# A change to a kernel

A Trainium2 kernel in Tile. Each change is traced through the code before it is run; then its result is given, and at the end why.

## The inputs

From the reference program:

~~~python
D_MODEL = 1024
BATCH = 1
SEQ = 1024
DEPTH = 1
CONV_WIDTH = D_MODEL
CONV_K = 3
HEAD_DIM = 64
N_Q_HEADS = 8
N_KV_HEADS = 2
GQA_GROUP = N_Q_HEADS // N_KV_HEADS
WINDOW = 128
BLOCK = WINDOW
ROPE_THETA = 10000.0
Q_WIDTH = N_Q_HEADS * HEAD_DIM
KV_WIDTH = N_KV_HEADS * HEAD_DIM
D_FF = 2816
FFN_CONV_K = 3
EPS = 1e-5
IN_SIZES = (CONV_WIDTH, CONV_WIDTH, CONV_WIDTH, Q_WIDTH, KV_WIDTH, KV_WIDTH, D_MODEL, D_MODEL)
IN_WIDTH = sum(IN_SIZES)
IN_SPLITS = tuple(int(c) for c in np.cumsum(IN_SIZES)[:-1])
kernel_name = "hybrid_shortconv_swa_sinks_convffn"
_drawn_inputs = setup_inputs
def setup_inputs(seed: int = 0) -> dict:
    key = jax.random.key(seed)
    ks = jax.random.split(key, 20)
    f32 = jnp.float32
    def nrm(k, shape, scale):
        return jax.random.normal(k, shape, f32) * scale
    x = jax.random.normal(ks[0], (BATCH, SEQ, D_MODEL), f32)
    positions = jnp.broadcast_to(jnp.arange(SEQ, dtype=jnp.int32), (BATCH, SEQ))
    return {
        "x": x,
        "positions": positions,
        "norm_mix_w": 1.0 + nrm(ks[1], (DEPTH, D_MODEL), 0.02),
        "w_in": nrm(ks[2], (DEPTH, D_MODEL, IN_WIDTH), D_MODEL ** -0.5),
        "b_in": nrm(ks[3], (DEPTH, IN_WIDTH), 0.02),
        "conv_mix_w": nrm(ks[4], (DEPTH, CONV_K, CONV_WIDTH), CONV_K ** -0.5),
        "w_conv_out": nrm(ks[5], (DEPTH, CONV_WIDTH, D_MODEL), CONV_WIDTH ** -0.5),
        "w_attn_out": nrm(ks[6], (DEPTH, Q_WIDTH, D_MODEL), Q_WIDTH ** -0.5),
        "b_attn_out": nrm(ks[7], (DEPTH, D_MODEL), 0.02),
        "sinks": nrm(ks[8], (DEPTH, N_Q_HEADS), 1.0),
        "w_mix_out": nrm(ks[9], (DEPTH, D_MODEL, D_MODEL), D_MODEL ** -0.5),
        "norm_ffn_w": 1.0 + nrm(ks[10], (DEPTH, D_MODEL), 0.02),
        "w_ffn_up": nrm(ks[11], (DEPTH, D_MODEL, 2 * D_FF), D_MODEL ** -0.5),
        "ffn_conv_w": nrm(ks[12], (DEPTH, FFN_CONV_K, D_FF), FFN_CONV_K ** -0.5),
        "ffn_conv_b": nrm(ks[13], (DEPTH, D_FF), 0.02),
        "w_ffn_down": nrm(ks[14], (DEPTH, D_FF, D_MODEL), D_FF ** -0.5),
        "norm_final_w": 1.0 + nrm(ks[15], (D_MODEL,), 0.02),
    }
def setup_inputs(seed=0):
    import zlib
    import numpy as np
    out = dict(_drawn_inputs(seed))
    spreads = {}
    factors = {'norm_mix_w': 2.783,
     'b_attn_out': 44.096,
     'sinks': 64.0,
     'norm_ffn_w': 12.652,
     'ffn_conv_b': 17.574,
     'norm_final_w': 8.172,
     'b_in': 3.464}
    for name, (base, spread) in spreads.items():
        noise = np.random.default_rng([zlib.crc32(name.encode()), seed]).standard_normal(out[name].shape)
        drawn = base * np.exp(spread * noise) if base else spread * noise
        out[name] = __import__('jax').numpy.asarray(drawn.astype(out[name].dtype))
    for name, factor in factors.items():
        out[name] = (out[name] * factor).astype(out[name].dtype)
    return out
~~~

## The kernel

This version passes the check below.

~~~python
from contextlib import ExitStack
import numpy as np
import concourse.bass as bass
import concourse.tile as tile
from concourse import mybir
from concourse._compat import with_exitstack
F32 = mybir.dt.float32
F32R = mybir.dt.float32r
I32 = mybir.dt.int32
AF = mybir.ActivationFunctionType
ALU = mybir.AluOpType
P = 128
D = 1024
T = 1024
KC = D // P
NT = T // P
DFF = 2816
NF = DFF // P
NG = NF // 2
HD = 64
WIN = 128
EPS = 1e-5
N_ACT = 16
N_TMP = 2
N_WARM = (16, 2, 5)
SCALE = HD ** -0.5
MAGIC = 12582912.0
TWO_PI = 6.283185307179586
NEG = -3.0e38
COL_BIN = 0
COL_CW = COL_BIN + 46
COL_BAO = COL_CW + 24
COL_FW = COL_BAO + 8
COL_FB = COL_FW + 3 * NF
COL_SINK = COL_FB + NF
N_COL = COL_SINK + 8
CST_ID = 0
CST_FREQ = 128
CST_MASK = CST_FREQ + 32
N_CST = CST_MASK + 512
U_Q, U_K, U_V = 0, 4, 5
U_C, U_X, U_B = 6, 14, 22
U_GC, U_GA = 30, 38
def pieces_of_inv_two_pi(n):
    from fractions import Fraction
    rest = 1 / (2 * Fraction(314159265358979323846264338327950288419716939937510, 10 ** 50))
    out = []
    for _ in range(n):
        e = 0
        while rest * Fraction(2) ** e < 2 ** 11:
            e += 1
        k = int(rest * Fraction(2) ** e)
        out.append(float(Fraction(k) / Fraction(2) ** e))
        rest -= Fraction(k) / Fraction(2) ** e
    return out
@with_exitstack
def hybrid_kernel(ctx, tc, x, pos, cst, pcol, norms, w_in, w_ao, w_co, w_mix, w_up, w_down, out):
    nc = tc.nc
    const = ctx.enter_context(tc.tile_pool(name="const", bufs=1))
    small = ctx.enter_context(tc.tile_pool(name="small", bufs=3))
    actp = ctx.enter_context(tc.tile_pool(name="actp", bufs=N_ACT))
    tmpp = ctx.enter_context(tc.tile_pool(name="tmpp", bufs=N_TMP))
    rawp = ctx.enter_context(tc.tile_pool(name="rawp", bufs=2))
    dram = ctx.enter_context(tc.tile_pool(name="dram", bufs=1, space=bass.MemoryType.DRAM))
    psum = tc.alloc_tile_pool(name="psum", bufs=4, space=bass.MemoryType.PSUM)
    midp = tc.alloc_tile_pool(name="midp", bufs=2)
    wp = tc.alloc_tile_pool(name="wp", bufs=3)
    edge = ctx.enter_context(tc.tile_pool(name="edge", bufs=1, side="right"))
    edge.tile([P, 744], F32, name="edge")
    big = tc.alloc_tile_pool(name="big", bufs=1, side="right")
    def act(name, dt=F32, shape=(P, T)):
        return actp.tile(list(shape), dt, name=name, tag="act")
    def tmp(name, dt=F32, shape=(P, T)):
        return tmpp.tile(list(shape), dt, name=name, tag="tmp")
    def mid(name, dt=F32, shape=(P, 4, T)):
        return midp.tile(list(shape), dt, name=name, tag="mid")
    def ps(name, shape=(P, T)):
        return psum.tile(list(shape), F32, name=name, tag="mm")
    cst_sb = const.tile([P, N_CST], F32, name="cst_sb")
    pcol_sb = const.tile([P, N_COL], F32, name="pcol_sb")
    ident = cst_sb[:, CST_ID:CST_ID + P]
    masks = [cst_sb[:, CST_MASK + 256 * i:CST_MASK + 256 * (i + 1)] for i in range(2)]
    eps = const.tile([P, 1], F32, name="eps")
    def pc(i):
        return pcol_sb[:, i:i + 1]
    def norm_weights(i):
        wb = act(f"nw{i}")
        tc.keep_in_program_order(nc.scalar.dma_start(wb, norms[i:i + 1, :].broadcast_to([P, D])))
        return wb
    def load_unit(src, name):
        raw = rawp.tile([P, 1024], F32, name=f"raw_{name}", tag="raw")
        nc.sync.dma_start(raw, src)
        return raw
    def split_unit(raw, name, spare=False, eng=None):
        if spare:
            hi, lo = act(f"wh_{name}", F32R), act(f"wl_{name}", F32R)
        else:
            hl = wp.tile([P, 2, 1024], F32R, name=f"w_{name}", tag="w")
            hi, lo = hl[:, 0], hl[:, 1]
        split(raw, hi, lo, eng)
        return hi, lo
    def unit(src, name, spare=False):
        return split_unit(load_unit(src, name), name, spare)
    def split(src, hi, lo, eng=None):
        first = nc.scalar.copy(hi, src)
        (eng or nc.vector).tensor_sub(lo, src, hi.bitcast(F32))
        return first
    def mm3(dst, ah, al, bh, bl, first, last):
        nc.tensor.matmul(dst, ah, bh, start=first, stop=False)
        nc.tensor.matmul(dst, ah, bl, start=False, stop=False)
        nc.tensor.matmul(dst, al, bh, start=False, stop=last)
    def rstd_of(sums, name):
        st = small.tile([P, 6], F32, name=f"st_{name}", tag="st")
        if len(sums) > 1:
            nc.vector.tensor_add(st[:, 0:1], sums[0], sums[1])
            sums = [st[:, 0:1]]
        nc.scalar.activation(st[:, 2:3], sums[0], AF.Sqrt, bias=eps, scale=1.0 / D)
        nc.vector.tensor_scalar(st[:, 1:2], sums[0], 1.0 / D, EPS, op0=ALU.mult, op1=ALU.add)
        nc.vector.reciprocal(st[:, 3:4], st[:, 2:3])
        nc.vector.scalar_tensor_tensor(st[:, 4:5], st[:, 3:4], st[:, 1:2], st[:, 3:4], op0=ALU.mult, op1=ALU.mult)
        nc.vector.tensor_scalar(st[:, 4:5], st[:, 4:5], -0.5, 1.5, op0=ALU.mult, op1=ALU.add)
        nc.vector.tensor_mul(st[:, 5:6], st[:, 3:4], st[:, 4:5])
        return st[:, 5:6]
    def square_sum(xt, junk, name):
        ss = small.tile([P, 1], F32, name=f"ss_{name}", tag="ss", bufs=4)
        nc.scalar.activation(junk, xt, AF.Square, accum_out=ss)
        return ss
    def norm_rows(xt, wb, name, alloc=act):
        y = alloc(f"y_{name}")
        r = rstd_of([square_sum(xt, y, name)], name)
        nc.vector.scalar_tensor_tensor(y, xt, r, wb, op0=ALU.mult, op1=ALU.mult)
        return y
    turned = {}
    def norm_cols(y, u, t, name, step=None):
        if step is not True:
            tp = turned[name] = ps(f"tp_{name}", (P, KC, P))
            for kc in range(KC):
                nc.tensor.transpose(tp[:, kc], y[:, kc * P:(kc + 1) * P], ident)
        if step is not False:
            cols = slice(t * P, (t + 1) * P)
            split(turned[name], u[:, 0, :, cols], u[:, 1, :, cols])
    def gemm_part(acc, w, u, cols, kcs=range(KC)):
        for kc in kcs:
            f = slice(kc * P, (kc + 1) * P)
            mm3(acc[:, cols], w[0][:, f], w[1][:, f], u[:, 0, kc, cols], u[:, 1, kc, cols], kc == 0, kc == KC - 1)
    halves = [slice(h * 512, (h + 1) * 512) for h in range(2)]
    def gemm_feat(w, u, name):
        acc = ps(f"ps_{name}")
        for cols in halves:
            gemm_part(acc, w, u, cols)
        return acc
    def rope_angles():
        v = nc.vector
        c = pieces_of_inv_two_pi(5)
        rt = mid("rt")
        cost, sint = [rt[:, i].rearrange("p (t a b f) -> p t a b f", t=NT, a=2, b=2) for i in range(2)]
        ang, rr, f, acc, a1, ri = [rt[:, 2 + i // 4, (i % 4) * 256:(i % 4 + 1) * 256].rearrange("p (t f) -> p t f", t=NT) for i in range(6)]
        a1r, ri, a2 = a1.bitcast(F32R), ri.bitcast(I32), ang
        yield v.tensor_copy(posf, posi)
        yield v.tensor_mul(ang, posf.unsqueeze(2).broadcast_to([P, NT, 32]),
                           cst_sb[:, CST_FREQ:CST_FREQ + 32].unsqueeze(1).broadcast_to([P, NT, 32]))
        yield v.tensor_copy(a1r, ang)
        yield v.tensor_sub(ang, ang, a1)
        yield v.tensor_scalar_mul(f, a1, c[0])
        yield v.tensor_copy(ri, f)
        yield v.tensor_copy(rr, ri)
        yield v.tensor_sub(acc, f, rr)
        v = nc.gpsimd
        for a, ci in ((a2, c[0]), (a1, c[1]), (a2, c[1]), (a1, c[2])):
            yield v.tensor_scalar_mul(f, a, ci)
            yield v.tensor_scalar_add(rr, f, MAGIC)
            yield v.tensor_scalar_sub(rr, rr, MAGIC)
            yield v.tensor_sub(f, f, rr)
            yield v.tensor_add(acc, acc, f)
        v = nc.vector
        for a, ci in ((a2, c[2]), (a1, c[3]), (a2, c[3]), (a1, c[4])):
            yield v.scalar_tensor_tensor(acc, a, ci, acc, op0=ALU.mult, op1=ALU.add)
        yield v.tensor_scalar_add(f, acc, MAGIC)
        yield v.tensor_scalar_sub(f, f, MAGIC)
        yield v.tensor_sub(ang, acc, f)
        yield v.tensor_scalar_add(acc, acc, 0.25)
        yield v.tensor_scalar_add(f, acc, MAGIC)
        yield v.tensor_scalar_sub(f, f, MAGIC)
        yield v.tensor_sub(rr, acc, f)
        for i in range(2):
            for dst, src, sign in ((cost, rr, 1), (sint, ang, 2 * i - 1)):
                nc.scalar.activation(dst[:, :, :, i], src.unsqueeze(2).broadcast_to([P, NT, 2, 32]), AF.Sin, scale=sign * TWO_PI)
        tables.extend([cost, sint])
    def turn_on(n=99):
        for _ in zip(range(n), angles):
            pass
    def rope_table(src, name):
        tp = ps(f"tp_{name}", (P, NT, P))
        for t in range(NT):
            nc.tensor.transpose(tp[:, t], src[:, t].rearrange("p a b f -> p (a b f)"), ident)
        dst = act(name)
        nc.scalar.copy(dst, tp.rearrange("p t q -> p (t q)"))
        return dst
    posi = const.tile([P, NT], I32, name="posi")
    warm = const.tile([P, 1], F32, name="warm")
    posf = const.tile([P, NT], F32, name="posf")
    u = big.tile([P, 2, KC, T], F32R, name="u1", tag="u")
    tables = []
    angles = rope_angles()
    xts, ys, early, ps_early = {}, {}, {}, {}
    zero = const.tile([P, 512], mybir.dt.bfloat16, name="zero")
    def keep_warm(n):
        z = ps("warm_up", (P, 512))
        for _ in range(n):
            nc.tensor.matmul(z, zero[:, :P], zero, start=True, stop=True)
    def load_x(t):
        xts[t] = act(f"x_{t}")
        nc.sync.dma_start(xts[t], x[t * P:(t + 1) * P, :])
    def rows_of(t):
        ys[t] = norm_rows(xts[t], wb, f"a{t}")
    def cols_of(t, step=None):
        norm_cols(ys[t], u, t, f"a{t}", step)
    def part(name, qt):
        if qt == 0:
            ps_early[name] = ps(f"ps_{name}")
        cols = slice(qt * 256, (qt + 1) * 256)
        for a, b in ((0, 0), (1, 0), (0, 1)):
            for kc in range(KC):
                f = slice(kc * P, (kc + 1) * P)
                nc.tensor.matmul(ps_early[name][:, cols], early[name][a][:, f], u[:, b, kc, cols],
                                 start=(a + b + kc) == 0, stop=b == 1 and kc == KC - 1)
    with tc.manual_schedule(engines={mybir.EngineType.PE, mybir.EngineType.Activation, mybir.EngineType.DVE, mybir.EngineType.SP, mybir.EngineType.Pool}):
        nc.vector.memset(eps, EPS)
        nc.scalar.activation(warm, eps, AF.Sqrt)
        nc.gpsimd.memset(zero, 0.0)
        keep_warm(N_WARM[0])
        load_x(0)
        nc.scalar.dma_start(posi, pos)
        nc.scalar.dma_start(cst_sb[:, CST_FREQ:CST_MASK], cst[:, CST_FREQ:CST_MASK])
        wb = act("nw0")
        nc.sync.dma_start(wb, norms[0:1, :].broadcast_to([P, D]))
        load_x(1)
        nc.sync.dma_start(cst_sb[:, :CST_FREQ], cst[:, :CST_FREQ])
        raw_k = load_unit(w_in[U_K], "k")
        load_x(2)
        load_x(3)
        raw_q0 = load_unit(w_in[U_Q], "q0")
        load_x(4)
        turn_on(2)
        rows_of(0)
        turn_on(1)
        rows_of(1)
        cols_of(0, False)
        keep_warm(N_WARM[1])
        cols_of(0, True)
        early["k"] = split_unit(raw_k, "k", eng=nc.gpsimd)
        turn_on(5)
        cols_of(1)
        keep_warm(N_WARM[2])
        raw_q1 = load_unit(w_in[U_Q + 1], "q1")
        load_x(5)
        load_x(6)
        load_x(7)
        nc.sync.dma_start(pcol_sb, pcol)
        nc.sync.dma_start(cst_sb[:, CST_MASK:], cst[:, CST_MASK:])
        rows_of(2)
        turn_on(20)
        early["q0"] = split_unit(raw_q0, "q0")
        rows_of(3)
        part("k", 0)
        cols_of(2)
        early["q1"] = split_unit(raw_q1, "q1")
        rows_of(4)
        part("q0", 0)
        cols_of(3)
        rows_of(5)
        part("q1", 0)
        part("k", 1)
        cols_of(4)
        rows_of(6)
        part("q0", 1)
        cols_of(5)
        rows_of(7)
        turn_on(4)
        part("q1", 1)
        part("k", 2)
        cols_of(6)
        turn_on(7)
        part("q0", 2)
        cols_of(7)
        turn_on()
        part("q1", 2)
        part("k", 3)
        table_cos = rope_table(tables[0], "cos")
        w_q2 = unit(w_in[U_Q + 2], "q2")
        part("q0", 3)
        table_sin = rope_table(tables[1], "sin")
        part("q1", 3)
    def rope_load(acc, col, name):
        r, sw = act(f"r_{name}"), act(f"sw_{name}")
        nc.scalar.activation(r, acc, AF.Identity, bias=pc(col))
        for b in range(4):
            o = b ^ 1
            nc.gpsimd.dma_start(sw[b * 32:(b + 1) * 32], r[o * 32:(o + 1) * 32])
        return r, sw, name
    def rope(part):
        r, sw, name = part
        q = tmp(f"q_{name}")
        nc.vector.tensor_mul(q, r, cos)
        nc.vector.tensor_mul(sw, sw, sin)
        nc.vector.tensor_add(q, q, sw)
        return q
    own = [slice(0, HD), slice(HD, P)]
    other = [own[1], own[0]]
    qs = [mid(f"qs{g}", F32R) for g in range(2)]
    ks = [act(f"ks{g}", F32R) for g in range(2)]
    kl = act("kl", F32R)
    def rope_keys(part):
        k = rope(part)
        for g in range(2):
            split(k[own[g]], ks[g][own[g]], kl[own[g]])
        for g in range(2):
            nc.vector.tensor_copy(ks[g][other[g]], ks[g][own[g]].bitcast(F32))
    def rope_queries(part, c):
        q = rope(part)
        for g in range(2):
            split(q[own[g]], qs[g][own[g], c], qs[g][other[g], c])
    turn = {"k": rope_load(ps_early["k"], COL_BIN + U_K, "k")}
    for i in range(2):
        turn[i] = rope_load(ps_early[f"q{i}"], COL_BIN + U_Q + i, f"q{i}")
    cos, sin = table_cos, table_sin
    ps_q2 = gemm_feat(w_q2, u, "q2")
    rope_keys(turn["k"])
    turn[2] = rope_load(ps_q2, COL_BIN + U_Q + 2, "q2")
    for i in range(2):
        rope_queries(turn[i], i)
    turn[3] = rope_load(gemm_feat(unit(w_in[U_Q + 3], "q3"), u, "q3"), COL_BIN + U_Q + 3, "q3")
    for i in range(2, 4):
        rope_queries(turn[i], i)
    pv = gemm_feat(unit(w_in[U_V], "v"), u, "v")
    vraw = act("vraw")
    nc.scalar.activation(vraw, pv, AF.Identity, bias=pc(COL_BIN + U_V))
    steps = [(n, g) for n in range(NT) for g in range(2)]
    fillers = [(U_GA + j, act) for j in range(8)] + [(U_C, tmp), (U_X, None)]
    filled = [None] * len(fillers)
    w_fill, ps_fill = {}, {}
    def fill_split(f, raw):
        w_fill[f] = split_unit(raw, f"fill{f}")
    def fill_part(f, h, kcs):
        if h == 0 and kcs[0] == 0:
            ps_fill[f] = ps(f"ps_fill{f}")
        gemm_part(ps_fill[f], w_fill[f], u, halves[h], kcs)
    def fill_evict(f):
        col, alloc = fillers[f]
        filled[f] = alloc(f"fill{f}")
        return nc.scalar.activation(filled[f], ps_fill[f], AF.Identity, bias=pc(COL_BIN + col))
    class Step:
        def __init__(self, i):
            self.n, self.g = steps[i]
            self.name = f"{self.n}{self.g}"
            self.queries = slice(self.n * P, (self.n + 1) * P)
        def scores(self):
            rows, g = own[self.g], self.g
            w0 = max(0, self.n - 1) * P
            kc = slice(w0, w0 + 256)
            self.s = ps(f"s{self.name}", (P, 4, 256))
            for c in range(4):
                nc.tensor.matmul(self.s[:, c], qs[g][:, c, self.queries], ks[g][:, kc], start=True, stop=False)
                nc.tensor.matmul(self.s[:, c], qs[g][rows, c, self.queries], kl[rows, kc], start=False, stop=True)
        def maxima(self):
            self.p = tmp(f"p{self.name}", F32, (P, 4, 256))
            self.st = st = small.tile([P, 5, 4], F32, name=f"sm{self.name}", tag="sm")
            for c in range(4):
                nc.vector.tensor_tensor_reduce(
                    out=self.p[:, c], in0=self.s[:, c], in1=masks[0 if self.n == 0 else 1], scale=SCALE,
                    scalar=pc(COL_SINK + 4 * self.g + c), op0=ALU.add, op1=ALU.max, accum_out=st[:, 0, c:c + 1])
            nc.vector.tensor_scalar_mul(st[:, 1], st[:, 0], -1.0)
            nc.vector.tensor_add(st[:, 3], st[:, 1], pcol_sb[:, COL_SINK + 4 * self.g:COL_SINK + 4 * self.g + 4])
        def exps(self):
            p, st = self.p, self.st
            for c in range(4):
                nc.scalar.activation(p[:, c], p[:, c], AF.Exp, bias=st[:, 1, c:c + 1], accum_out=st[:, 2, c:c + 1])
            nc.scalar.activation(st[:, 4], st[:, 3], AF.Exp)
        def norms(self):
            p, st = self.p, self.st
            nc.vector.tensor_add(st[:, 2], st[:, 2], st[:, 4])
            nc.vector.reciprocal(st[:, 3], st[:, 2])
            nc.vector.tensor_mul(p, p, st[:, 3].unsqueeze(2).broadcast_to([P, 4, 256]))
        def turn(self):
            self.pt = pt = ps(f"pt{self.name}", (P, 2, 4, P))
            for k2 in range(2):
                for c in range(4):
                    nc.tensor.transpose(pt[:, k2, c], self.p[:, c, k2 * P:(k2 + 1) * P], ident)
        def split(self):
            self.hl = [act(f"p{x}{self.name}", F32R, (P, 2, 4, P)) for x in "hl"]
            split(self.pt, *self.hl)
        def values(self):
            n0 = max(0, self.n - 1)
            self.o = ps(f"o{self.name}", (P, 4, P))
            for i in range(4):
                nc.tensor.matmul(self.o, vs[self.g][:, n0 + i // 2], self.hl[i % 2][:, i // 2], start=i == 0, stop=i == 3)
        def rest(self):
            self.os = act(f"os{self.name}", F32, (P, 4, P))
            r = other[self.g]
            return nc.scalar.copy(self.os[r], self.o[r])
        def total(self):
            r = own[self.g]
            nc.vector.tensor_add(self.os[r], self.o[r], self.os[other[self.g]])
        def store(self):
            r = own[self.g]
            return split(self.os[r], qs[0][r, :, self.queries], qs[1][r, :, self.queries])
    for f in range(2):
        fill_split(f, load_unit(w_in[U_GA + f], f"fill{f}"))
    fill_part(0, 0, range(KC))
    fill_part(0, 1, range(KC))
    tv = ps("tv", (P, NT, P))
    for t in range(NT):
        nc.tensor.transpose(tv[:, t], vraw[:, t * P:(t + 1) * P], ident)
    vs = [act(f"vs{g}", F32R, (P, NT, P)) for g in range(2)]
    for g in range(2):
        split(tv[:, :, own[g]], vs[g][:, :, own[g]], vs[g][:, :, other[g]])
    tc.keep_in_program_order(nc.scalar.activation(warm, eps, AF.Exp))
    raws = {}
    with tc.manual_schedule(engines={mybir.EngineType.PE, mybir.EngineType.Activation, mybir.EngineType.DVE}):
        st = [Step(i) for i in range(len(steps))]
        fill_part(1, 0, range(KC))
        st[0].scores()
        fill_evict(0)
        st[0].maxima()
        fill_part(1, 1, range(KC))
        st[0].exps()
        st[0].norms()
        fill_split(2, load_unit(w_in[U_GA + 2], "fill2"))
        for i, step in enumerate(st):
            nxt = st[i + 1] if i + 1 < len(st) else None
            prev = st[i - 1] if i else None
            f, h = 2 + i // 2, i % 2
            if h == 0 and f + 1 < len(fillers):
                raws[f + 1] = load_unit(w_in[fillers[f + 1][0]], f"fill{f + 1}")
            if nxt:
                nxt.scores()
            if h == 0:
                fill_evict(f - 1)
            if prev:
                prev.rest()
            step.turn()
            if nxt:
                nxt.maxima()
            if prev:
                prev.total()
            step.split()
            if nxt:
                nxt.exps()
            fill_part(f, h, range(KC))
            if nxt is st[-1]:
                nxt.norms()
            if prev:
                prev.store()
            if nxt and nxt is not st[-1]:
                nxt.norms()
            if f + 1 in raws and h == 1:
                fill_split(f + 1, raws[f + 1])
            if i == len(st) - 3:
                raw_ao = [load_unit(w_ao[q], f"ao{q}") for q in range(2)]
            if i == len(st) - 1:
                wa = [split_unit(raw_ao[0], "ao0")]
            step.values()
        st[-1].rest()
        st[-1].total()
        after_attention = st[-1].store().ins
        wa.append(split_unit(raw_ao[1], "ao1"))
    gas = filled[:8]
    def conv_c(i):
        c = tmp(f"c{i}")
        nc.scalar.activation(c, gemm_feat(unit(w_in[U_C + i], f"c{i}"), u, f"c{i}"), AF.Identity, bias=pc(COL_BIN + U_C + i))
        return c
    def conv_x(i, c, px=None):
        if px is None:
            px = gemm_feat(unit(w_in[U_X + i], f"x{i}"), u, f"x{i}")
        nc.vector.scalar_tensor_tensor(c, px, pc(COL_BIN + U_X + i), c, op0=ALU.add, op1=ALU.mult)
        t = tmp(f"cv{i}")
        nc.vector.tensor_scalar_mul(t, c, pc(COL_CW + 2 * 8 + i))
        nc.vector.scalar_tensor_tensor(t[:, 1:], c[:, :-1], pc(COL_CW + 8 + i), t[:, 1:], op0=ALU.mult, op1=ALU.add)
        nc.vector.scalar_tensor_tensor(t[:, 2:], c[:, :-2], pc(COL_CW + i), t[:, 2:], op0=ALU.mult, op1=ALU.add)
        return t
    def conv_b(i, t, z):
        pb = gemm_feat(unit(w_in[U_B + i], f"b{i}"), u, f"b{i}")
        nc.vector.scalar_tensor_tensor(t, pb, pc(COL_BIN + U_B + i), t, op0=ALU.add, op1=ALU.mult)
        split(t, z[:, i % 2, 0], z[:, i % 2, 1])
    t_0 = conv_x(0, filled[8], ps_fill[9])
    ms = gas
    for q in range(4):
        if q > 1:
            wa.append(unit(w_ao[q], f"ao{q}"))
        for jj in range(2):
            j = 2 * q + jj
            with tc.issue_after(after_attention):
                nc.scalar.activation(gas[j], gas[j], AF.Sigmoid)
            ya = ps(f"ya{j}")
            for cols in halves:
                for c in range(4):
                    f = slice((jj * 4 + c) * P, (jj * 4 + c + 1) * P)
                    mm3(ya[:, cols], wa[q][0][:, f], wa[q][1][:, f], qs[0][:, c, cols], qs[1][:, c, cols], c == 0, c == 3)
            nc.vector.scalar_tensor_tensor(ms[j], ya, pc(COL_BAO + j), gas[j], op0=ALU.add, op1=ALU.mult)
    ycs = [None] * 8
    zs = [None] * 4
    def conv_out(gr, hc):
        wc = unit(w_co[gr, hc], f"co{gr}{hc}")
        z = zs[gr]
        for jj in range(4):
            j = 4 * hc + jj
            yp = ps(f"yp{gr}{j}")
            for cols in halves:
                for k2 in range(2):
                    f = slice(k2 * 512 + jj * P, k2 * 512 + (jj + 1) * P)
                    mm3(yp[:, cols], wc[0][:, f], wc[1][:, f], z[:, k2, 0, cols], z[:, k2, 1, cols], k2 == 0, k2 == 1)
            if gr == 0:
                ycs[j] = act(f"yc{j}")
                nc.vector.tensor_copy(ycs[j], yp)
            else:
                nc.vector.tensor_add(ycs[j], yp, ycs[j])
    for gr in range(4):
        z = zs[gr] = mid(f"z{gr}", F32R, (P, 2, 2, T))
        if gr == 0:
            t = t_0
        else:
            c = conv_c(2 * gr)
            conv_out(gr - 1, 0)
            t = conv_x(2 * gr, c)
            conv_out(gr - 1, 1)
        conv_b(2 * gr, t, z)
        c = conv_c(2 * gr + 1)
        t = conv_x(2 * gr + 1, c)
        conv_b(2 * gr + 1, t, z)
    merged = []
    def gate_conv(j):
        gs = tmp(f"gc{j}")
        nc.scalar.activation(gs, gemm_feat(unit(w_in[U_GC + j], f"gc{j}"), u, f"gc{j}"), AF.Sigmoid, bias=pc(COL_BIN + U_GC + j))
        return gs
    def merge(j, gs):
        nc.vector.tensor_mul(gs, gs, ycs[j])
        nc.vector.tensor_add(gs, gs, ms[j])
        hi, lo = act(f"mh{j}", F32R), act(f"ml{j}", F32R)
        split(gs, hi, lo)
        merged.append((hi, lo))
    def token_tile(pairs, wts, t, name):
        yp = ps(f"{name}_{t}")
        tok = slice(t * P, (t + 1) * P)
        for hc in range(2):
            dst = yp[:, hc * 512:(hc + 1) * 512]
            for k, (hi, lo) in enumerate(pairs):
                wh, wl = wts[k // 2][hc]
                f = slice((k % 2) * 512, (k % 2 + 1) * 512)
                mm3(dst, hi[:, tok], lo[:, tok], wh[:, f], wl[:, f], k == 0, k == len(pairs) - 1)
        return yp
    def token_weights(w, gr, name, spare=False):
        return [unit(w[gr, hc], f"{name}{gr}{hc}", spare) for hc in range(2)]
    x1 = [None] * NT
    def add_first(t, yp):
        if t % 4 == 0:
            x1m = mid(f"x1_{t // 4}")
            for i in range(4):
                x1[t + i] = x1m[:, i]
        xr = tmp(f"xr{t}")
        tc.keep_in_program_order(nc.sync.dma_start(xr, x[t * P:(t + 1) * P, :]))
        nc.vector.tensor_add(x1[t], yp, xr)
    def add_next(t, yp):
        nc.vector.tensor_add(x1[t], yp, x1[t])
    def token_group(pairs, w, gr, name, add):
        wts = [token_weights(w, gr, name)]
        for t in range(NT):
            add(t, token_tile(pairs, wts, t, f"{name}p{gr}"))
    gs = gate_conv(0)
    conv_out(3, 0)
    gs1 = gate_conv(1)
    conv_out(3, 1)
    merge(0, gs)
    merge(1, gs1)
    for j in range(2, 4):
        merge(j, gate_conv(j))
    token_group(merged[0:2], w_mix, 0, "mx", add_first)
    for j in range(4, 6):
        merge(j, gate_conv(j))
    for j in range(6, 8):
        merge(j, gate_conv(j))
    tc.keep_in_program_order(nc.scalar.activation(warm, eps, AF.Sqrt))
    token_group(merged[2:4], w_mix, 1, "mx", add_next)
    wb = norm_weights(1)
    big.release()
    blka = tc.alloc_tile_pool(name="blka", bufs=8, side="right", reuse_waits="tile")
    xsp = dram.tile([NT, P, D], F32, name="xsp")
    hsp = dram.tile([NF, P, T], F32, name="hsp")
    def blk(pool, name, dt=F32R, shape=(P, 4, 512)):
        return pool.tile(list(shape), dt, name=name, tag="blk")
    uf = {}
    bs = {}
    banks1 = []
    def bank1(name, shape=(P, 512)):
        return banks1[0].tile(list(shape), F32, name=name, tag="mm")
    def rows2(t):
        ys[t] = norm_rows(x1[t], wb, f"b{t}", tmp)
        nc.gpsimd.dma_start(xsp[t], x1[t])
    def cols2(t):
        th, cols = t // 4, slice(t % 4 * P, (t % 4 + 1) * P)
        for kh in range(2):
            if (kh, th) not in uf:
                uf[kh, th] = blk(blka, f"uf{kh}{th}", F32)
            tp = ps(f"tp_b{t}{kh}", (P, 4, P)) if t < 6 else bank1(f"tp_b{t}{kh}", (P, 4, P))
            for kc in range(4):
                nc.tensor.transpose(tp[:, kc], ys[t][:, (kh * 4 + kc) * P:(kh * 4 + kc + 1) * P], ident)
            nc.scalar.copy(uf[kh, th][:, :, cols], tp)
    def parts_of(pool, key, name):
        if key not in bs:
            bs[key] = blk(pool, f"b{name}h"), blk(pool, f"b{name}l")
        return bs[key]
    def block_parts(pool, key, src, cols, name):
        hi, lo = parts_of(pool, key, name)
        split(src, hi[:, :, cols], lo[:, :, cols])
    whole = slice(0, 512)
    wts = [token_weights(w_mix, 2, "mx", True), token_weights(w_mix, 3, "mx")]
    raws_up, parts_up, sums_up = {}, {}, {}
    where = {1: 0, 2: 1, 4: 2}
    PLAIN = 2
    def load_up(p):
        pools = (rawp, "raw") if p == 0 else (actp, "act")
        raws_up[p] = [pools[0].tile([P, 2, 512], F32, name=f"ru{p}{i}", tag=pools[1]) for i in range(2)]
        for i in range(2):
            nc.sync.dma_start(raws_up[p][i], w_up[2 * p + 1 - i])
    def block_of(p, i):
        return raws_up[p][i // 2][:, (0, 1, 1, 0)[i]]
    def sum_up(p, j, eng):
        if p not in sums_up:
            sums_up[p] = [act(f"su{p}{i}", F32, (P, 2, 512)) for i in range(2)] if p == PLAIN else blk(blka, f"su{p}", F32)
        st = sum_of(p)
        a, b = {1: (block_of(p, 3), block_of(p, 2)), 2: (st[0], block_of(p, 0)),
                3: (block_of(p, 0), block_of(p, 3)), 4: (st[1], block_of(p, 1))}[j]
        eng.tensor_add(st[j - 1], a, b)
    def sum_of(p):
        t = sums_up[p]
        return [t[i // 2][:, i % 2] if p == PLAIN else t[:, i] for i in range(4)]
    def prep_up(p, q, eng=None, step=None):
        eng = eng or nc.vector
        src = None
        if step != 1:
            for j in {6: (1, 2), 7: (3,), 3: (4,)}.get(q, ()) if p >= PLAIN else ():
                sum_up(p, j, eng)
            parts_up[p, q] = act(f"pu{p}{q}", F32R, (P, 2, 512))
        src = block_of(p, q) if p < PLAIN else block_of(p, where[q]) if q in where else sum_of(p)[{5: 0, 6: 1, 7: 2, 3: 3}[q]]
        t = parts_up[p, q]
        if step != 1:
            nc.scalar.copy(t[:, 0], src)
        if step != 0:
            nc.vector.tensor_sub(t[:, 1], src, t[:, 0].bitcast(F32))
    banks, tabs = {}, {}
    factor = {1: "11", 2: "21", 3: "22", 4: "t4", 5: "t1", 6: "t2", 7: "t3"}
    bank_of = {1: "z", 2: "z", 6: "w", 7: "x", 4: "x", 5: "y", 3: "y"}
    def bank(p, q):
        key = p, q[0] if p < PLAIN else bank_of[q]
        if key not in banks:
            banks[key] = bank1(f"p{key[1]}{p}")
        return banks[key]
    def product(p, q):
        if p < PLAIN:
            w, (bh, bl), more, done = parts_up[p, q[1]], bs[q[2]], q[1] in (1, 2), q[1] in (1, 2)
        else:
            w, (bh, bl), more, done = parts_up[p, q], bs[factor[q]], q in (2, 4, 3), True
        dst = bank(p, q)
        for kc in range(4):
            f = slice(kc * P, (kc + 1) * P)
            first, last = kc == 0 and not more, kc == 3 and done
            for i, (a, b) in enumerate(((w[:, 0, f], bh), (w[:, 0, f], bl), (w[:, 1, f], bh))):
                nc.tensor.matmul(dst, a, b[:, kc], start=first and i == 0, stop=last and i == 2, skip_group_check=p >= PLAIN and more)
    v = nc.vector
    def copy_first(p):
        tabs[p] = act(f"uv{p}", F32, (P, 2, 512)), rawp.tile([P, T], F32, name=f"ga{p}", tag="raw"), tmp(f"gt{p}")
        nc.scalar.copy(tabs[p][0][:, 0], banks[p, "z"])
    def take_v(p):
        uv = tabs[p][0]
        v.tensor_sub(uv[:, 0], banks[p, "w"], uv[:, 0])
    def take_u(p):
        uv = tabs[p][0]
        v.tensor_add(uv[:, 1], banks[p, "x"], uv[:, 0])
    def take_22(p):
        uv, a, _ = tabs[p]
        v.tensor_sub(a[:, 512:], uv[:, 1], banks[p, "y"])
    def take_21(p):
        uv, a, t = tabs[p]
        v.tensor_add(a[:, :512], banks[p, "x"], uv[:, 0])
        nc.scalar.activation(t, a, AF.Identity, bias=pc(COL_FB + p), scale=pc(COL_FW + 2 * NF + p))
    def taps(p):
        _, a, t = tabs[p]
        v.scalar_tensor_tensor(t[:, 1:], a[:, :-1], pc(COL_FW + NF + p), t[:, 1:], op0=ALU.mult, op1=ALU.add)
        v.scalar_tensor_tensor(t[:, 2:], a[:, :-2], pc(COL_FW + p), t[:, 2:], op0=ALU.mult, op1=ALU.add)
    def silu(p):
        t = tabs[p][2]
        nc.scalar.activation(t, t, AF.Silu)
    def take_12(p):
        uv = tabs[p][0]
        v.tensor_sub(uv[:, 0], banks[p, "y"], uv[:, 0])
    def gated(p):
        uv, _, t = tabs[p]
        v.tensor_mul(t[:, :512], banks[p, "z"], t[:, :512])
        v.tensor_mul(t[:, 512:], uv[:, 0], t[:, 512:])
        nc.gpsimd.dma_start(hsp[p], t)
    def plain_first(p):
        tabs[p] = None, rawp.tile([P, T], F32, name=f"ga{p}", tag="raw"), tmp(f"gt{p}")
        nc.scalar.copy(tabs[p][1][:, :512], banks[p, "x"])
    def plain_rest(p):
        _, a, t = tabs[p]
        nc.scalar.copy(a[:, 512:], banks[p, "y"])
        nc.scalar.activation(t, a, AF.Identity, bias=pc(COL_FB + p), scale=pc(COL_FW + 2 * NF + p))
    def plain_gated(p):
        t = tabs[p][2]
        v.tensor_mul(t[:, :512], banks[p, "z"], t[:, :512])
        v.tensor_mul(t[:, 512:], banks[p, "w"], t[:, 512:])
        nc.gpsimd.dma_start(hsp[p], t)
    steps_of = {1: [(1, copy_first)], 6: [(1, take_v)], 7: [(1, take_u)], 5: [(1, take_22)], 2: [],
                4: [(1, take_21), (2, taps), (3, silu)], 3: [(1, take_12), (3, gated)],
                ("x", 2, "21"): [(1, plain_first)], ("y", 2, "22"): [(1, plain_rest), (2, taps), (3, silu)],
                ("w", 1, "22"): [(3, plain_gated)]}
    for t in range(NT):
        add_next(t, token_tile(merged[4:8], wts, t, "mxp2"))
        rows2(t)
        if t > 1:
            cols2(t - 2)
        if t == 4:
            load_up(0)
        if t == 6:
            for kh, key in ((0, "11"), (1, "21")):
                block_parts(blka, key, uf[kh, 0], whole, key)
            prep_up(0, 3)
            prep_up(0, 2)
    wp.release()
    midp.release()
    psum.release()
    banks1.append(tc.alloc_tile_pool(name="psum1", bufs=8, space=bass.MemoryType.PSUM, reuse_waits="tile"))
    blkb = tc.alloc_tile_pool(name="blkb", bufs=7, reuse_waits="tile")
    def token_sums():
        b11, b12, b21, b22 = [uf[k] for k in ((0, 0), (0, 1), (1, 0), (1, 1))]
        def first(pool, key, src):
            bs[key] = [blk(pool, f"b{key}h")]
            nc.scalar.copy(bs[key][0], src)
        def second(pool, key, src):
            bs[key].append(blk(pool, f"b{key}l"))
            v.tensor_sub(bs[key][1], src, bs[key][0].bitcast(F32))
        v.tensor_sub(b11, b11, b12)
        yield first(blkb, "t1", b11)
        v.tensor_sub(b12, b12, b22)
        yield first(blkb, "t3", b12)
        yield second(blkb, "t1", b11)
        v.tensor_add(b22, b22, b11)
        yield
        yield second(blka, "t3", b12)
        yield first(blka, "t2", b22)
        yield v.tensor_sub(b21, b21, b22)
        yield second(blkb, "t2", b22)
        yield first(blka, "t4", b21)
        yield second(blkb, "t4", b21)
    sums = token_sums()
    load_up(1)
    beside = {0: lambda: (prep_up(0, 0), prep_up(0, 1), cols2(6)), 1: lambda: (prep_up(1, 3), prep_up(1, 2)),
              2: lambda: (prep_up(1, 0), prep_up(1, 1)), 3: lambda: (cols2(7), block_parts(blkb, "12", uf[0, 1], whole, "12")),
              4: lambda: (block_parts(blkb, "22", uf[1, 1], whole, "22"), load_up(2))}
    for n in range(10):
        beside[5 + n] = lambda: next(sums)
    KEEP, EARLY = 5, 3
    begun, weights_down = {}, {}
    def down_parts(c, half, early=False):
        if c not in weights_down:
            raw = act(f"rd{half}{c}")
            nc.sync.dma_start(raw.rearrange("p (h n) -> p h n", h=2), w_down[c // 2].rearrange("h p (b n) -> p b h n", b=2)[:, c % 2])
            if early:
                w = [act(f"wd{half}{c}{i}", F32R) for i in range(2)]
            else:
                t = blk(blka, f"wd{half}{c}", F32R, (P, 2, T))
                w = [t[:, 0], t[:, 1]]
            split(raw, *w)
        else:
            w = weights_down[c]
        hr = rawp.tile([P, 512], F32, name=f"hr{half}{c}", tag="raw")
        nc.sync.dma_start(hr, hsp[c, :, half * 512:(half + 1) * 512])
        h = act(f"hp{half}{c}", F32R, (P, 2, 512))
        split(hr, h[:, 0], h[:, 1])
        return h, w
    LEAD = 6
    order = [(p, q) for p in range(PLAIN) for q in (("x", 3, "11"), ("x", 2, "21"), ("z", 0, "11"), ("z", 1, "21"))]
    order += [(p, q) for i in range(2) for p in range(PLAIN) for q in ((("y", 3, "12"), ("w", 0, "12")), (("y", 2, "22"), ("w", 1, "22")))[i]]
    order += [(p, q) for p in range(PLAIN, NF) for q in (1, 6, 7, 5, 2, 4, 3)]
    with tc.manual_schedule(engines={mybir.EngineType.PE, mybir.EngineType.Activation, mybir.EngineType.DVE, mybir.EngineType.SP}):
        for n in range(len(order) + 3):
            if n < len(order):
                product(*order[n])
            for lag in (1, 2, 3):
                if 0 <= n - lag < len(order):
                    p1, q1 = order[n - lag]
                    for l, step in steps_of.get(q1, ()):
                        if l == lag:
                            step(p1)
            if n in beside:
                beside[n]()
            for step in (1, 0):
                m = n + LEAD - step
                if m < len(order) and order[m][0] >= PLAIN:
                    if order[m][1] == 7 and step == 0 and order[m][0] + 1 < NF and order[m][0] + 1 not in raws_up:
                        load_up(order[m][0] + 1)
                    prep_up(*order[m], step=step)
            m = n + LEAD - len(order)
            if m >= 0 and m % 2 == 0 and m < 2 * EARLY:
                begun[m // 2] = down_parts(m // 2, 0, True)
    wb = norm_weights(2)
    squares = act("squares")
    def down_products(yp, i, c, hc, part):
        h, w = part
        tok = slice(i * P, (i + 1) * P)
        cols = slice(hc * 512, (hc + 1) * 512)
        mm3(yp[hc], h[:, 0, tok], h[:, 1, tok], w[0][:, cols], w[1][:, cols], c == turns[0], c == turns[-1])
    def finish(t, yp, pieces, products):
        rows = slice(t * P, (t + 1) * P)
        xt, y = tmp(f"xt{t}"), act(f"y_f{t}")
        nc.sync.dma_start(xt, xsp[t])
        sums = []
        for i, cols in enumerate(pieces):
            products(cols)
            for hc in range(cols.start // 512, cols.stop // 512):
                nc.vector.tensor_add(xt[:, halves[hc]], yp[hc], xt[:, halves[hc]])
            sums.append(square_sum(xt[:, cols], squares[:, cols], f"f{t}{i}"))
            nc.vector.tensor_mul(y[:, cols], xt[:, cols], wb[:, cols])
        r = rstd_of(sums, f"f{t}")
        if t == NT - 1:
            nc.scalar.mul(y[:, halves[0]], y[:, halves[0]], r)
            nc.sync.dma_start(out[rows, halves[0]], y[:, halves[0]])
            nc.vector.tensor_scalar_mul(y[:, halves[1]], y[:, halves[1]], r)
            nc.scalar.dma_start(out[rows, halves[1]], y[:, halves[1]])
        else:
            nc.scalar.mul(y, y, r)
            nc.sync.dma_start(out[rows, :], y)
    for half in range(2):
        yps = [[bank1(f"dnp{half}{i}{hc}") for hc in range(2)] for i in range(4)]
        turns = list(range(NF)) if half == 0 else list(range(NF - KEEP, NF)) + list(range(NF - KEEP))
        for c in turns[:-KEEP]:
            part = begun.pop(c) if c in begun else down_parts(c, half)
            weights_down.pop(c, None)
            for i in range(4):
                for hc in range(2):
                    down_products(yps[i], i, c, hc, part)
        kept = [(c, down_parts(c, half)) for c in turns[-KEEP:]]
        weights_down.update({c: part[1] for c, part in kept})
        if half == 0:
            for c in turns[-KEEP:-KEEP + 2]:
                begun[c] = down_parts(c, 1)
        for i in range(4):
            last = half == 1 and i == 3
            def products(cols):
                for hc in range(cols.start // 512, cols.stop // 512):
                    for c, part in kept:
                        down_products(yps[i], i, c, hc, part)
            finish(half * 4 + i, yps[i], halves if last else [slice(0, D)], products)
    blkb.release()
    blka.release()
    banks1[0].release()
def _units_of_columns(w, starts):
    cols = np.concatenate([np.asarray(s) for s in starts])
    v = w[:, cols].reshape(KC, P, len(starts), P)
    return np.ascontiguousarray(v.transpose(2, 1, 0, 3)).reshape(len(starts), P, KC * P)
def _units_of_row_pairs(w):
    n = w.shape[0] // (2 * P)
    v = w.reshape(n, 2, P, 2, 512)
    return np.ascontiguousarray(v.transpose(0, 3, 2, 1, 4)).reshape(n, 2, P, 1024)
def _layout(x, positions, norm_mix_w, w_in, b_in, conv_mix_w, w_conv_out, w_attn_out, b_attn_out, sinks,
            w_mix_out, norm_ffn_w, w_ffn_up, ffn_conv_w, ffn_conv_b, w_ffn_down, norm_final_w):
    a = np.arange
    q0, k0 = 3 * D, 3 * D + 512
    starts = [np.concatenate([q0 + c * HD + a(HD), q0 + (4 + c) * HD + a(HD)]) for c in range(4)]
    starts += [k0 + a(P), k0 + P + a(P)]
    for base in (D, 2 * D, 0, k0 + 2 * P, k0 + 2 * P + D):
        starts += [base + j * P + a(P) for j in range(8)]
    win = _units_of_columns(w_in[0], starts)
    rows = np.concatenate([np.concatenate([c * HD + a(HD), (4 + c) * HD + a(HD)]) for c in range(4)])
    wao = w_attn_out[0][rows].reshape(4, P, 4, 2, P).transpose(2, 1, 3, 0, 4)
    ups = []
    for i in range(NF):
        ups += [i * P + a(P), DFF + i * P + a(P)]
    cols = [
        b_in[0][np.stack(starts, 1)],
        conv_mix_w[0].reshape(3 * 8, P).T,
        b_attn_out[0].reshape(8, P).T,
        ffn_conv_w[0].reshape(3 * NF, P).T,
        ffn_conv_b[0].reshape(NF, P).T,
        np.broadcast_to(sinks[0][None, :], (P, 8)),
    ]
    cst = np.zeros((P, N_CST), np.float32)
    cst[:, CST_ID:CST_ID + P] = np.eye(P, dtype=np.float32)
    q, k = a(P)[:, None], a(256)[None, :]
    cst[:, CST_MASK:CST_MASK + 256] = np.where(k <= q, 0.0, NEG)
    rel = q + P - k
    cst[:, CST_MASK + 256:CST_MASK + 512] = np.where((rel >= 0) & (rel < WIN), 0.0, NEG)
    expo = -(2.0 * a(32)) / HD
    cst[:, CST_FREQ:CST_FREQ + 32] = np.power(10000.0, expo).astype(np.float32)
    return {
        "x": x[0],
        "pos": positions.reshape(NT, P).T,
        "cst": cst,
        "pcol": np.concatenate(cols, axis=1),
        "norms": np.stack([norm_mix_w[0], norm_ffn_w[0], norm_final_w]),
        "w_in": win,
        "w_ao": wao.reshape(4, P, 1024),
        "w_co": _units_of_row_pairs(w_conv_out[0]),
        "w_mix": _units_of_row_pairs(w_mix_out[0]),
        "w_up": _units_of_columns(w_ffn_up[0], ups),
        "w_down": _units_of_row_pairs(w_ffn_down[0]),
    }
def kernel(**inputs):
    import concourse.bacc as _bacc
    from concourse.bass_utils import run_bass_kernel_spmd as _run
    laid = _layout(**{n: np.asarray(v) for n, v in inputs.items()})
    nc = _bacc.Bacc("TRN2", target_bir_lowering=False, num_devices=1)
    arrays, args = {}, []
    for name, v in laid.items():
        v = np.ascontiguousarray(v)
        arrays[f"in_{name}"] = v
        args.append(nc.dram_tensor(f"in_{name}", v.shape, mybir.dt.from_np(v.dtype), kind="ExternalInput").ap())
    args.append(nc.dram_tensor("out_0", (T, D), F32, kind="ExternalOutput").ap())
    with tile.TileContext(nc, schedule_with_timeline_sim=True) as tc:
        hybrid_kernel(tc, *args)
    r = _run(nc, [arrays], core_ids=[0])
    return np.asarray(r.results[0]["out_0"]).reshape(1, T, D)
~~~

## The check

Each version is built for the chip and then run in the instruction-level simulator with its race detector on. The run must end, and the outputs must be finite and agree with the reference within bounds. A version can fail by a data race, a semaphore race, a deadlock, NaN or inf, wrong values, a read of memory that it has not written, or a refusal by the build. The simulator fills memory that was never written with NaN and refuses most reads of bytes that still belong to an earlier tile. Tile gives a tile its slot at its first write; tiles of one tag take their slots in the order in which the code first writes them, while other ready work may be reordered; a deadlock over slots is found when the kernel is built.

## Change 1, to the kernel above

~~~diff
--- before.py
+++ after.py
@@ -740,24 +740,23 @@
             v.tensor_sub(bs[key][1], src, bs[key][0].bitcast(F32))
         v.tensor_sub(b11, b11, b12)
         yield first(blkb, "t1", b11)
-        v.tensor_sub(b12, b12, b22)
+        nc.gpsimd.tensor_sub(b12, b12, b22)
         yield first(blkb, "t3", b12)
         yield second(blkb, "t1", b11)
+        yield second(blka, "t3", b12)
         v.tensor_add(b22, b22, b11)
-        yield
-        yield second(blka, "t3", b12)
+        nc.gpsimd.tensor_sub(b21, b21, b22)
         yield first(blka, "t2", b22)
-        yield v.tensor_sub(b21, b21, b22)
         yield second(blkb, "t2", b22)
         yield first(blka, "t4", b21)
         yield second(blkb, "t4", b21)
     sums = token_sums()
     load_up(1)
-    beside = {0: lambda: (prep_up(0, 0), prep_up(0, 1), cols2(6)), 1: lambda: (prep_up(1, 3), prep_up(1, 2)),
+    beside = {0: lambda: (prep_up(0, 0), prep_up(0, 1)), 1: lambda: (cols2(6), prep_up(1, 3), prep_up(1, 2)),
               2: lambda: (prep_up(1, 0), prep_up(1, 1)), 3: lambda: (cols2(7), block_parts(blkb, "12", uf[0, 1], whole, "12")),
               4: lambda: (block_parts(blkb, "22", uf[1, 1], whole, "22"), load_up(2))}
-    for n in range(10):
-        beside[5 + n] = lambda: next(sums)
+    for n in (5, 6, 7, 8, 9, 11, 12, 13):
+        beside[n] = lambda: next(sums)
     KEEP, EARLY = 5, 3
     begun, weights_down = {}, {}
     def down_parts(c, half, early=False):
~~~

### Trace

1. Hunks in order.
 - `token_sums`: the `b12` subtraction moves from VectorE to GpSimd. `second(blka, "t3", b12)` now stands before `v.tensor_add(b22, b22, b11)`. The `b21` subtraction goes to GpSimd and to before `first(blka, "t2", b22)`. Two yields go. Touched: the four `uf` tiles and slots of `blka` and `blkb`.
 - `beside`: `cols2(6)` moves from n=0 to n=1. Touched: two banks of `banks1`, `uf[*, 1]`, `ys[6]`.
 - The step list: ten values of n become eight.

2. Does the generator run dry? The yields left are first t1, first t3, second t1, second t3, first t2, second t2, first t4, second t4: eight. The list 5, 6, 7, 8, 9, 11, 12, 13 has eight entries. No StopIteration follows.

3. Are the GpSimd operands legal? `uf` tiles come from `blk(blka, ..., F32)`, which are [128,4,512] in SBUF. GpSimd may not touch PSUM, and here it does not. Pool is absent from this block's `manual_schedule` engines, but Tile tracks the read and write dependences on `b12`, `b22`, `b21`, so semaphores order them against ScalarE and VectorE.

4. Is the arithmetic the same? `b11-b12`, then `b12-b22` with old `b22`, then `b22+b11`, then `b21-b22` with new `b22`. The values used by t1, t3, t2, t4 are unchanged. `b12` is overwritten only after `b11-b12` has read it. No value fault.

5. Does moving `cols2(6)` upset the banks or the tmp slots? The `bank1` order stays x0, tp60, tp61, z0, tp70, tp71, x1, z1, y0, and so on, because product n=1 reuses x0. `ys[6]` is one of two `tmp` tiles. The next claim on `tmp` is `gt0`, whose tile is named in `plain_first` at n=2 and first written later still, in `plain_rest`. The transposes at n=1 precede it on TensorE. `block_parts(blkb, "12", uf[0, 1], ...)` at n=3 follows both `cols2` calls. This place holds.

6. Slots of `blka`: `bufs=8`, one tag "blk". Writes before the loop, in order: `uf00`, `uf10` at `cols2(0)`; `uf01`, `uf11` at `cols2(4)`; then `11h`, `11l`, `21h`, `21l` from `block_parts` at t=6. That is eight, so the pool is full. The ninth tile is `bt3l`, written by `second(blka, "t3", b12)`. The question is which of the eight is free by then.

7. Candidates for the ninth slot, by last accessor:
 - `11h/l`, `21h/l`: read by `product` through `factor` 1: "11" and 2: "21" for every p from `PLAIN` up to NF-1, so held to the loop's end.
 - `uf01` (`b12`): read by the very instruction `v.tensor_sub(bs[key][1], src, ...)` that needs the slot.
 - `uf10` (`b21`): still to be read by `nc.gpsimd.tensor_sub(b21, b21, b22)` and by both t4 parts.
 - `uf11` (`b22`): still to be read by the add and both t2 parts.
 - `uf00` (`b11`): read by `v.tensor_add(b22, b22, b11)`, its last use.

8. Old order by hand: next 4 (n=8) ran the add and a bare `yield`; next 5 (n=9) ran second t3. `uf00` had then had its last reader earlier on VectorE, so `bt3l` took its slot.

9. New order by hand: next 3 (n=7) runs second t1; next 4 (n=8) runs second t3; next 5 (n=9) runs the add. At n=8 second t3 needs a slot, and the earliest that can come free is `uf00`'s, released only after the add. Both are VectorE instructions, and the block lists `mybir.EngineType.DVE` under `manual_schedule`, so they stay in the written order. Second t3 waits for the add, and the add stands behind second t3.

10. Can another path break the cycle? Moving the add to another engine would, but it is still `v.tensor_add`. The pool still needs some tile released, and step 7 finds none that can be released before the add. Moving the `b12` and `b21` subtractions to GpSimd frees nothing: `b21`'s subtraction needs the new `b22`, which the blocked add produces.

11. `blkb` for completeness: 7 slots take 12h, 12l, 22h, 22l, t1h, t3h, t1l. The eighth, t2l, now comes at n=11, after `product(*order[11])`, the last reader of "12", has been written. TensorE needs nothing from that VectorE step to run it, so that place would hold.

12. Weighing: the operands, values, yield count and banks check out. The `blka` order is a certain cycle on every schedule, since VectorE's order is fixed. The forecast is a slot deadlock that the build should report, before any simulated run.

Verdict before the run: it deadlocks (chance of passing: 3 in 100).

### Result

The version deadlocked.

~~~text
DeadlockException: Deadlock detected!
Tile bt3l_5675 (needed by I-5676, InstTensorTensor from kernel.py::740) is waiting for a slot of tag 'blk' of pool 'blka' (bufs=8); all of that tag's slots are held by b11h_5415, b11l_5416, b21h_5419, b21l_5420, uf00_5195, uf01_5401, uf10_5202, uf11_5408.
If the tiles on a line above must be live at the same time, raise bufs= for their tag or give some of them another tag.
  line 917, in kernel: with tile.TileContext(nc, schedule_with_timeline_sim=True) as tc:
~~~

## Trying a fix

Step 9 found this fault: `bt3l_5675` is the low part of t3, I-5676 on line 740 is the subtraction in `second`, and `uf00_5195` is held for the add behind it. A repair must write the last use of `b11` before that claim.

~~~diff
--- before.py
+++ after.py
@@ -744,6 +744,6 @@
         yield first(blkb, "t3", b12)
         yield second(blkb, "t1", b11)
+        v.tensor_add(b22, b22, b11)
         yield second(blka, "t3", b12)
-        v.tensor_add(b22, b22, b11)
         nc.gpsimd.tensor_sub(b21, b21, b22)
         yield first(blka, "t2", b22)
~~~

The add now stands before second t3 on VectorE, so `uf00` can give up its slot. `uf01` then frees one for `t2h`, and `uf11` one for `t4h`; the eight yields stay. In `blkb`, `t2l` at n=11 takes a slot of "12", read last by `product(*order[11])`. The add waits for GpSimd's read of old `b22`, which needs nothing later. A second fault from the GpSimd order or the moved `cols2(6)` is the remaining, small risk. Chance of passing: 88 in 100.

The patched version passed the check.

The run confirms that writing the add before second t3 removes the deadlock, and the outputs agree; the patched version was not run on a chip. The patch cures the fault and adds no more order than the slot needs. It gives up one part of the change, second t3 ahead of the add. It is not the only repair to consider, so the "must" before the patch is too strict: the message also names a higher `bufs=` or another tag, and neither was run. No run tested the other hunks alone.

## Why change 1 failed

The message shows the rule at work: with all slots of a tag held, a new tile's first write needs some holder's last use to come before it, and where both stand on one engine kept in written order, that use must be written first. Before the change, the add and a bare `yield` stood ahead of second t3, and that order alone protected the claim.

On a chip. The build stops while the instructions are being ordered, so no program exists and nothing reaches a chip.

The trace in hindsight. Steps 6, 7 and 9 decided the case, and they hold: the full pool, the one holder that could be freed, and the written order on VectorE.

The pass of the patched version bears out steps 2 to 5 for the simulator, since it keeps the GpSimd subtractions, the moved `cols2(6)` and the list of eight. It also bears out step 11, with t2l at n=11. Step 10's remark about moving the add to another engine was not run.

To carry over. When a change moves instructions and one of them first writes a tile of a full tag, list the slot holders and check that some holder's last use can run without waiting, directly or through other instructions, for that write. Where both stand on one engine kept in program order, the last use must be written ahead of it.
